# A change to a kernel

A Trainium2 kernel in Tile for eight cores. Each change is traced through the code before it is run; then its result is given, and at the end why.

## The inputs

From the reference program:

~~~python
D_MODEL = 2048
BATCH = 1
SEQ = 512
DEPTH = 1
SGU_WIDTH = D_MODEL // 2
SGU_CHUNK = 128
SGU_GROUPS = 8
SGU_GROUP_DIM = SGU_WIDTH // SGU_GROUPS
HY_WIDTH = D_MODEL // 2
HY_ORDER = 2
HY_SHORT = 3
HY_EMB = 33
HY_BANDS = (HY_EMB - 1) // 2
HY_FILTER_HIDDEN = 64
HY_DIRS = 2
HY_DECAY_TARGET = 1e-2
HY_FAST_DECAY = 0.3
HY_SLOW_DECAY = 1.5
HY_FILTER_INIT_SCALE = 0.05
N_BRANCHES = 2
D_FF = 4 * D_MODEL
IN_WIDTH = 2 * SGU_WIDTH + (HY_ORDER + 1) * HY_WIDTH + N_BRANCHES * D_MODEL
N_MOD = 6
DEEPNORM_ALPHA = (2.0 * DEPTH) ** 0.25
DEEPNORM_BETA = (8.0 * DEPTH) ** -0.25
LN_EPS = 1e-5
kernel_name = "hybrid_gmlp_hyena_deepnorm_adaln_block"
~~~

The reference program's inputs, by name, type and shape, before any split over the cores:

~~~text
x: bfloat16 [1, 512, 2048]
c: bfloat16 [1, 2048]
w_ada: bfloat16 [1, 2048, 12288]
b_ada: bfloat16 [1, 12288]
w_in: bfloat16 [1, 2048, 9216]
b_in: bfloat16 [1, 9216]
sgu_ln_g: bfloat16 [1, 1024]
sgu_ln_b: bfloat16 [1, 1024]
sgu_w: bfloat16 [1, 8, 128, 128]
sgu_b: bfloat16 [1, 8, 128]
hy_conv_w: bfloat16 [1, 3, 3072]
hy_conv_b: bfloat16 [1, 3072]
hy_w1: bfloat16 [1, 33, 64]
hy_b1: bfloat16 [1, 64]
hy_w2: bfloat16 [1, 64, 64]
hy_b2: bfloat16 [1, 64]
hy_freq: bfloat16 [1, 64]
hy_w3: bfloat16 [1, 64, 4096]
hy_skip: bfloat16 [1, 2, 1024]
w_branch_a: bfloat16 [1, 1024, 2048]
w_branch_b: bfloat16 [1, 1024, 2048]
w_o: bfloat16 [1, 2048, 2048]
b_o: bfloat16 [1, 2048]
ln1_g: bfloat16 [1, 2048]
ln1_b: bfloat16 [1, 2048]
w_m1: bfloat16 [1, 2048, 8192]
b_m1: bfloat16 [1, 8192]
w_m2: bfloat16 [1, 8192, 2048]
b_m2: bfloat16 [1, 2048]
ln2_g: bfloat16 [1, 2048]
ln2_b: bfloat16 [1, 2048]
~~~

## The kernel

This version passes the check below. Parts that the changes do not touch are left out, as marked.

~~~python
import math
import ml_dtypes
import numpy as np
import concourse.bass as bass
import concourse.tile as tile
from concourse import mybir
BF = mybir.dt.bfloat16
F32 = mybir.dt.float32
ACT = mybir.ActivationFunctionType
ALU = mybir.AluOpType
AX = mybir.AxisListType
GROUPS = [list(range(8))]
AXES = ("core_a", "core_b", "hbm")
L = 512
ALPHA = 2.0 ** 0.25
EPS = 1e-5
MAGIC = 1.5 * 2.0 ** 23
def input_shard_spec():
    return {
        "x": (None, None, AXES),
        "c": (None, AXES),
        "w_ada": (None, AXES, None),
# ... lines 23 to 38 left out
def _split3(a):
    a = a.astype(np.float32)
    hi = a.astype(ml_dtypes.bfloat16)
    r = a - hi.astype(np.float32)
    mid = r.astype(ml_dtypes.bfloat16)
    lo = (r - mid.astype(np.float32)).astype(ml_dtypes.bfloat16)
    return hi, mid, lo
def _tiles(m):
    return np.ascontiguousarray(m.reshape(4, 128, m.shape[1]).transpose(1, 0, 2))
# ... lines 48 to 53 left out
    dft = np.stack([_tiles(np.cos(half)), _tiles(np.sin(half))], 1).astype(bf)
# ... lines 55 to 63 left out
    eye = np.eye(128, dtype=np.float32)
    return dict(dft=dft, kdft=kdft, feats=np.ascontiguousarray(feats), win=win, eye=eye.astype(bf))
def kernel(tc, ins, outs):
    nc = tc.nc
    class Ordered:
        def __init__(self, eng, names):
            self.eng, self.names = eng, names
        def __getattr__(self, n):
            f = getattr(self.eng, n)
            if n not in self.names:
                return f
            return lambda *a, **k: tc.keep_in_program_order(f(*a, **k))
# ... lines 76 to 79 left out
    K = {n: nc.inline_tensor(a, name="const_" + n) for n, a in _constants().items()}
    I = {n: a for n, a in ins.items()}
    out = outs[0]
    pid = nc.sync.partition_id()
    dma = Ordered(nc.sync, ("dma_start",)).dma_start
    with tc.sbuf_pool(name="sb", bufs=1) as sb, tc.psum_pool(name="ps", bufs=1) as pp:
        def T(shape, dt=F32, name=None, tag=None):
            return sb.tile(list(shape), dt, name=name, tag=tag or name)
        def acc(name):
            return pp.tile([128, 512], F32, name=name, tag="acc", bufs=3)
        def ch(name):
            return pp.tile([128, 512], F32, name=name, tag="ch", bufs=3)
        turn = [0]
        def any_acc(name):
            turn[0] += 1
            return (acc, ch)[turn[0] % 2](name)
        def sm(name, shape=(128, 512), dt=F32):
            return pp.tile(list(shape), dt, name=name, tag="sm", bufs=2)
        def block(outs_, n, name):
            return tc.collective(replica_groups=GROUPS, shared_outs=outs_, sems=n, stream=name)
        def send(cc, i, dst, src, sync, pat):
            inc = cc.remote_dma_broadcast_einops(dst, src, remote_sem=cc.sems[i], repeat=pat)
            tc.keep_in_program_order(cc.last_trigger)
            cc.wait_inc(cc.sems[i], inc, acquire=[sync])
        def xchg(dst, src, pat, name):
            with block([dst], 1, name) as cc:
                send(cc, 0, dst, src, cc.shared_outs[0], pat)
        crow = T([2, 128], BF, "crow")
        s.dma_start(out=crow[:], in_=I["c"][0, :].rearrange("(a b) -> a b", b=128))
# ... lines 109 to 112 left out
        eye = T([128, 128], BF, "eye")
        dma(out=eye[:], in_=K["eye"][:, :])
# ... lines 115 to 119 left out
        rowsb = T([15, 128], BF, "rowsb")
# ... lines 121 to 123 left out
        dma(out=feats[:], in_=K["feats"][:, :, :])
        w1 = T([33, 64], BF, "w1")
        dma(out=w1[:], in_=I["hy_w1"][0])
# ... lines 127 to 129 left out
        dma(out=w2r[:], in_=I["hy_w2"][0])
        wina = T([128, 16 * 1152], BF, "wina", tag="RB")
        win = wina[:, 0:16 * 640].rearrange("p (k g c) -> p k g c", k=16, c=128)
        wgt = wina[:, 16 * 640:16 * 1152].rearrange("p (g k c) -> p g k c", g=2, c=256)
# ... lines 134 to 136 left out
        KS = [2 * r + j for j in range(2) for r in range(8)]
        def load_win(k):
            dma(out=win[:, k], in_=w5[k * 128:(k + 1) * 128, :, bass.ds(pid * 128, 128)])
# ... lines 140 to 142 left out
        dma(out=w3[:], in_=I["hy_w3"][0].rearrange("h (g c) -> h g c", c=1024)[:, :, bass.ds(pid * 128, 128)])
        wind = T([128, 4, 128], BF, "wind", tag="a2")
        dma(out=wind[:], in_=K["win"][:, :].rearrange("(n p) c -> p n c", p=128)[:, :, bass.ds(pid * 128, 128)])
        skr = T([1, 2, 128], BF, "skr")
        dma(out=skr[:], in_=I["hy_skip"][:, :, :])
        ct = T([128, 16384], BF, "ct")
        xall = ct[:, 0:8192].rearrange("p (r j f) -> p r j f", r=8, j=2)
        wo = ct[:, 8192:12288].rearrange("p (k c) -> p k c", c=256)
        gt = ct[:, 12288:14336].rearrange("p (n a c) -> p n a c", n=4, c=128)
        spec = ct[:, 14336:16384].rearrange("p (k i o c) -> p k i o c", k=4, i=2, o=2)
        et = T([128, 16384], BF, "et")
        kdft = et[:, 0:4096].rearrange("p (i n f) -> p i n f", i=2, n=4)
        dft = et[:, 4096:8192].rearrange("p (i n f) -> p i n f", i=2, n=4)
        yall = [et[:, 0:4096].rearrange("p (r f) -> p r f", r=8), et[:, 8192:12288].rearrange("p (r f) -> p r f", r=8)]
# ... lines 157 to 168 left out
        mods = T([128, 96], F32, "mods")
        def modpart(lo, hi, wsl, nm, mid=(-1, None)):
            n = hi - lo
            pm = sm("pm" + nm)
            for q in range(n):
                if q == mid[0]:
                    mid[1]()
                for j in range(2):
                    pe.matmul(pm[:, q:q + 1], wsl(j, q), csil[:, j:j + 1], start=(j == 0), stop=(j == 1))
            part = T([128, n], F32, "mpart" + nm)
            v.tensor_copy(part[:], pm[:, 0:n])
            return part
        def modsum(al, lo, hi):
            v.tensor_reduce(mods[:, lo:hi], al.rearrange("p r f -> p f r"), AX.X, ALU.add)
            v.tensor_tensor(mods[:, lo:hi], mods[:, lo:hi], badc[:, lo:hi], ALU.add)
        pb = sm("pb", (128, 96), BF)
        badc = T([128, 96], F32, "badc")
        def bias():
            pe.transpose(pb[:], badar[:], eye[0:96, 0:96])
            v.tensor_copy(badc[:], pb[:])
# ... lines 189 to 213 left out
        sgw = T([128, 128], BF, "sgw")
        small.append(lambda: dma(out=sgw[:], in_=I["sgu_w"][0, 0]))
        lbrb = T([1, 128], BF, "lbrb")
        small.append(lambda: dma(out=lbrb[:], in_=I["sgu_ln_b"][:, :]))
        sbrb = T([1, 128], BF, "sbrb")
# ... lines 219 to 223 left out
        dma(out=kdft, in_=K["kdft"][:, :, :, :])
        dma(out=dft, in_=K["dft"][:, :, :, :])
# ... lines 226 to 232 left out
        lrow = T([32, 128], BF, "lrow")
        dma(out=lrow[0:16, :], in_=I["ln1_g"][0, :].rearrange("(a b) -> a b", b=128))
        dma(out=lrow[16:32, :], in_=I["ln1_b"][0, :].rearrange("(a b) -> a b", b=128))
        dma(out=wba, in_=I["w_branch_a"][0].rearrange("(k p) c -> p k c", p=128))
        dma(out=wbb, in_=I["w_branch_b"][0].rearrange("(k p) c -> p k c", p=128))
        rt = T([128, 16384], BF, "rt")
        wada2 = rt[:].rearrange("p (b j c) -> p b j c", b=4, j=2)
        wm1 = rt[:].rearrange("p (b k c) -> p b k c", b=4, k=16)
        l2r = T([128, 3, 256], BF, "l2r")
        def load_late():
            for i in range(4):
                dma(out=wada2[:, i], in_=wav[:, :, 4096 + i * 2048:6144 + i * 2048])
            for j, n in enumerate(("ln2_g", "ln2_b", "b_m2")):
                dma(out=l2r[:, j, :], in_=I[n][:, :].to_broadcast([128, 256]))
# ... lines 247 to 253 left out
        def sin_layer(p_in, b, nm):
            y = T([64, 512], F32, "sy" + nm, tag=f"q{b}")
            v.tensor_scalar(y[:], p_in, fb[:, 2:3], fb[:, b:b + 1], ALU.mult, ALU.add)
            n = T([64, 512], F32, "sn" + nm, tag="q2")
            v.tensor_scalar(n[:], y[:], MAGIC, MAGIC, ALU.add, ALU.subtract)
            v.tensor_tensor(y[:], y[:], n[:], ALU.subtract)
            return y
# ... lines 261 to 271 left out
        xf = xall.rearrange("p r j f -> p (r j) f")
        def modulate(i):
            k = KS[i]
            v.tensor_scalar(xf[:, k, :], xf[:, k, :], sc1p[:, k:k + 1], mods[:, k:k + 1], ALU.mult, ALU.add)
        ones = T([128, 128], BF, "ones")
        v.memset(ones[:], 1.0)
        onesf = T([1, 128], F32, "onesf")
        v.memset(onesf[:], 1.0)
        pacc = {g: (ch if g > 1 else acc)(f"pin{g}") for g in range(5)}
        def inproj(i):
            k = KS[i]
            for g in (2, 3, 4, 0):
                pe.matmul(pacc[g][:], win[:, k, g, :], xf[:, k, :], start=(i == 0), stop=(i == 15))
            for n in range(4):
                pe.matmul(pacc[1][:, n * 128:(n + 1) * 128], xf[:, k, n * 128:(n + 1) * 128], win[:, k, 1, :],
                          start=(i == 0 and n == 0), stop=False, skip_group_check=True)
        for i in range(3):
            modulate(i)
        p2 = sm("p2")
        pe.matmul(p2[0:64, :], w2[:], h1[:], start=True, stop=True)
        y2 = sin_layer(p2[0:64, :], 1, "2")
        h2f = T([64, 512], BF, "h2f", tag="a4")
        s.activation(h2f[:], y2[:], ACT.Sin, scale=6.283185)
        for i in range(3, 8):
            modulate(i)
        w3p = T([64, 2, 2, 128], BF, "w3p", tag="a3")
        for i in range(6):
            inproj(i)
        v.tensor_tensor(w3p[:, 0], w3[:, 0:2], w3[:, 2:4], ALU.add)
        v.tensor_tensor(w3p[:, 1], w3[:, 0:2], w3[:, 2:4], ALU.subtract)
        def filt(n):
            p = sm(f"pg{n}")
            pe.matmul(p[:], h2f[:, n * 128:(n + 1) * 128], w3p[:].rearrange("h a b c -> h (a b c)"), start=True, stop=True)
            v.tensor_tensor(gt[:, n], p[:].rearrange("p (a c) -> p a c", c=128),
                            wind[:, n, :].unsqueeze(1).to_broadcast([128, 4, 128]), ALU.mult)
            if n == 0:
                v.scalar_tensor_tensor(gt[0:1, 0, 0:2, :], skr[:], 1.0 / 512.0, gt[0:1, 0, 0:2, :], ALU.mult, ALU.add)
        for i in range(6, 16):
            if i >= 8:
                modulate(i)
            inproj(i)
            if i in (8, 9, 10, 11):
                filt(i - 8)
            if i == 13:
                cola = T([128, 21], F32, "cola")
                pra = sm("pra", (128, 21), BF)
                pe.transpose(pra[:], rowsa[:], eye[0:21, 0:21])
                v.tensor_copy(cola[:], pra[:])
        for n in range(4):
            pe.matmul(pacc[1][:, n * 128:(n + 1) * 128], ones[0:1, :], vbr[:], start=False, stop=(n == 3), skip_group_check=True)
        zc = T([128, 3, 512], BF, "zc", tag="SZ")
        zps = [T([128, 514], F32, f"zp{g}", tag=f"z{g}") for g in range(3)]
        c0s = [T([128, 512], F32, f"cv{g}", tag=f"q{g}") for g in range(3)]
# ... lines 325 to 327 left out
        def conv_a(g):
            s.activation(zps[g][:, 1:513], pacc[2 + g][:], ACT.Identity, bias=cola[:, 2 + g:3 + g])
            s.activation(c0s[g][:], zps[g][:, 0:512], ACT.Identity, bias=cola[:, 18 + g:19 + g], scale=cola[:, 9 + g:10 + g])
        def conv_v(g):
            zp, c0 = zps[g], c0s[g]
            v.scalar_tensor_tensor(c0[:], zp[:, 1:513], cola[:, 12 + g:13 + g], c0[:], ALU.mult, ALU.add)
            v.scalar_tensor_tensor(zc[:, g, :], zp[:, 2:514], cola[:, 15 + g:16 + g], c0[:], ALU.mult, ALU.add)
        def spectrum(kt):
            p = sm(f"psp{kt}")
            for ri in range(2):
                for n in range(4):
                    pe.matmul(p[:, ri * 256:(ri + 1) * 256], kdft[:, ri, n, kt * 128:(kt + 1) * 128],
                              gt[:, n, 2 * ri:2 * ri + 2, :].rearrange("p a c -> p (a c)"), start=(n == 0), stop=(n == 3))
            s.copy(spec[:, kt].rearrange("p a b c -> p (a b c)"), p[:])
        ut = T([128, 4, 128], BF, "ut0", tag="b0")
        x1t = T([128, 4, 128], BF, "x1t", tag="b1")
        def tok_major(src, dst):
            p = sm(f"pzt{src}", (128, 512), BF)
            for n in range(4):
                pe.transpose(p[:, n * 128:(n + 1) * 128], zc[:, src, n * 128:(n + 1) * 128], eye[:])
            v.tensor_copy(dst[:].rearrange("p n c -> p (n c)"), p[:])
# ... lines 349 to 358 left out
        uT = T([128, 512], BF, "uT", tag="a0")
        vg = T([128, 4, 128], F32, "vg", tag="q5")
        vst = T([128, 8], F32, "vst")
        vsq = T([128, 128], F32, "vsq")
        for n in range(4):
            s.activation(vg[:, n, :], pacc[1][:, n * 128:(n + 1) * 128], ACT.Gelu, accum_out=vst[:, n:n + 1])
        s.activation(uT[:], pacc[0][:], ACT.Gelu, bias=cola[:, 0:1])
        for n in range(4):
            s.activation(vsq[:], vg[:, n, :], ACT.Square, accum_out=vst[:, 4 + n:5 + n])
        vsa = T([128, 8, 8], F32, "vsa")
        xchg(vsa[:], vst[:], "R p f -> S p R f", "vs")
        yfs = [T([128, 4, 128], BF, f"yf{i}", tag=("b3", "a1")[i]) for i in range(2)]
        def forward(o, u):
            pf = [ch(f"pf{o}{i}") for i in range(2)]
            for i in range(2):
                for kt in range(4):
                    for n in range(4):
                        pe.matmul(pf[i][:, kt * 128:(kt + 1) * 128], dft[:, i, n, kt * 128:(kt + 1) * 128], u[:, n, :],
                                  start=(n == 0), stop=(n == 3))
            return pf
        def product(o, pf):
            uc = pf[0][:].rearrange("p (k c) -> p k c", c=128)
            us = pf[1][:].rearrange("p (k c) -> p k c", c=128)
            kr = spec[:, :, 0, o, :]
            ki = spec[:, :, 1, o, :]
            tmp = [T([128, 4, 128], F32, f"ct{i}", tag=f"q{i}") for i in range(4)]
            v.tensor_tensor(tmp[0][:], uc, kr, ALU.mult)
            v.tensor_tensor(tmp[3][:], uc, ki, ALU.mult)
            v.tensor_tensor(tmp[1][:], us, ki, ALU.mult)
            v.tensor_tensor(yfs[0][:], tmp[0][:], tmp[1][:], ALU.add)
            v.tensor_tensor(tmp[2][:], us, kr, ALU.mult)
            v.tensor_tensor(yfs[1][:], tmp[2][:], tmp[3][:], ALU.subtract)
        gates = [[T([128, 512], BF, f"gate{g}{j}") for j in range(2)] for g in range(2)]
        pgt = {}
        def gate(g, j, k0, k1):
            if k0 == 0:
                pgt[g, j] = acc(f"pgt{g}{j}")
            p = pgt[g, j]
            for k in range(k0, k1):
                pe.matmul(p[:], wgt[:, g, k, j * 128:(j + 1) * 128], xf[:, k, :], start=(k == 0), stop=(k == 15))
            if k1 == 16:
                s.activation(gates[g][j][:], p[:], ACT.Sigmoid, bias=cola[:, 5 + 2 * g + j:6 + 2 * g + j])
        pf = forward(0, ut)
        conv_v(2)
        tok_major(1, x1t)
        product(0, pf)
        v.tensor_copy(wada2[0:1, 0, 0, 0:1], vst[0:1, 0:1])
        load_late()
        gate(0, 0, 0, 16)
        pi = ch("pi0")
        for n in range(4):
            for i in range(2):
                for kt in range(4):
                    pe.matmul(pi[:, n * 128:(n + 1) * 128], dft[:, i, kt, n * 128:(n + 1) * 128], yfs[i][:, kt, :],
                              start=(i == 0 and kt == 0), stop=(i == 1 and kt == 3))
        ut1 = T([128, 4, 128], BF, "ut1", tag="b2")
        v.tensor_tensor(ut1[:].rearrange("p n c -> p (n c)"), pi[:], x1t[:].rearrange("p n c -> p (n c)"), ALU.mult)
        prw = sm("prw", (128, 16), BF)
        pe.transpose(prw[:, 0:15], rowsb[:], eye[0:15, 0:15])
        colb = T([128, 15], F32, "colb")
        v.tensor_copy(colb[:], prw[:, 0:15])
        pwt = sm("pwt", (128, 128), BF)
        pe.transpose(pwt[:], sgw[:], eye[:])
        wsT = T([128, 128], BF, "wsT")
        v.tensor_copy(wsT[:], pwt[:])
        gate(0, 1, 0, 8)
        pf = forward(1, ut1)
        product(1, pf)
        prs = sm("prs")
        pe.matmul(prs[0:1, 0:128], ones[:, 0:1], wsT[:], start=True, stop=True)
        rsr = T([1, 128], F32, "rsr", tag="vsq")
        v.tensor_copy(rsr[:], prs[0:1, 0:128])
        lbr = T([1, 128], F32, "lbr")
        v.tensor_copy(lbr[:], lbrb[:])
        gate(0, 1, 8, 16)
        prb = sm("prb")
        pe.matmul(prb[:, 0:128], lbr[:], rsr[:], start=True, stop=False)
        pe.matmul(prb[:, 0:128], ones[0:1, :], sbrb[:], start=False, stop=True)
        rb = T([128, 128], F32, "rb")
        v.tensor_copy(rb[:], prb[:, 0:128])
        vs = T([128, 8], F32, "vs")
        v.tensor_reduce(vs[:], vsa[:].rearrange("p r f -> p f r"), AX.X, ALU.add)
        v.tensor_scalar(vs[:], vs[:], 1.0 / 1024.0, None, ALU.mult)
        vm2 = T([128, 4], F32, "vm2")
        v.tensor_tensor(vm2[:], vs[:, 0:4], vs[:, 0:4], ALU.mult)
        v.tensor_tensor(vm2[:], vs[:, 4:8], vm2[:], ALU.subtract)
        vr = T([128, 4], F32, "vr")
        v.tensor_scalar(vm2[:], vm2[:], EPS, None, ALU.add)
        s.activation(vm2[:], vm2[:], ACT.Sqrt)
        v.reciprocal(vr[:], vm2[:])
        vn = T([128, 4, 128], BF, "vn", tag="a2")
        for n in range(4):
            v.tensor_scalar(vn[:, n, :], vg[:, n, :], vs[:, n:n + 1], vr[:, n:n + 1], ALU.subtract, ALU.mult)
        gate(1, 0, 0, 8)
        pi = ch("pi1")
        for i in range(2):
            for kt in range(4):
                pe.matmul(pi[:], yfs[i][:, kt, :], dft[:, i, kt, :], start=(i == 0 and kt == 0), stop=(i == 1 and kt == 3))
        pmx = sm("pmx")
        for n in range(4):
            pe.matmul(pmx[:, n * 128:(n + 1) * 128], vn[:, n, :], wsT[:], start=True, stop=True)
        mx = T([128, 4, 128], F32, "mx", tag="q4")
        v.scalar_tensor_tensor(mx[:], pmx[:].rearrange("p (n q) -> p n q", q=128), colb[:, 0:1],
                               rb[:].unsqueeze(1).to_broadcast([128, 4, 128]), ALU.mult, ALU.add)
        ya = T([128, 512], BF, "ya", tag="a3")
        v.tensor_tensor(ya[:], mx[:].rearrange("p n q -> p (n q)"), uT[:], ALU.mult)
        xchg(yall[0], ya[:], "R p f -> S p R f", "ya")
        yb = T([128, 512], BF, "yb", tag="b4")
        v.tensor_tensor(yb[:], pi[:], zc[:, 2, :], ALU.mult)
        xchg(yall[1], yb[:], "R p f -> S p R f", "yb")
        v.tensor_copy(wo[0:1, 0, 0:1], yb[0:1, 0:1])
        dma(out=wo, in_=I["w_o"][0].rearrange("(k p) c -> p k c", p=128))
        gate(1, 0, 8, 16)
        gate(1, 1, 0, 16)
        mpb = modpart(32, 80, lambda j, q: wada2[:, q // 16, j, q % 16 * 128:(q % 16 + 1) * 128], "b")
        malb = T([128, 8, 48], F32, "malb", tag="mal")
        xchg(malb[:], mpb[:], "R p f -> S p R f", "mb")
        mixall = ct[:, 0:8192].rearrange("p (h r j f) -> p h r j f", h=2, r=8, j=2)
        qall = T([128, 2, 8, 2, 258], BF, "qall", tag="RD")
        stall = T([8, 2, 2, 512], BF, "stall", tag="SZ")
        malg = T([128, 8, 16], F32, "malg")
        ta = T([128, 2, 512], F32, "ta", tag="RJ")
        m1v = I["w_m1"][0].rearrange("(k p) c -> p k c", p=128)
        m2v = I["w_m2"][0].rearrange("(r f p) c -> p f r c", r=8, f=8)
        wm2 = et[:].rearrange("p (f r c) -> p f r c", f=8, r=8)
        def load_wm1(c):
            for q in range(2):
                dma(out=wm1[:, c, 8 * q:8 * q + 8, :], in_=m1v[:, 8 * q:8 * q + 8, c * 256:(c + 1) * 256])
        load_wm1(0)
        def bra(h):
            hs = slice(h * 256, (h + 1) * 256)
            for j in range(2):
                p = acc(f"pa{h}{j}")
                for k in range(8):
                    pe.matmul(p[:, 0:256], wba[:, k, j * 128:(j + 1) * 128], yall[0][:, k, hs], start=(k == 0), stop=(k == 7))
                v.tensor_tensor(ta[:, j, hs], p[:, 0:256], gates[0][j][:, hs], ALU.mult)
        plr = sm("plr", (128, 32), BF)
        pe.transpose(plr[:], lrow[:], eye[0:32, 0:32])
        lng = T([128, 32], F32, "lng")
        v.tensor_copy(lng[:], plr[:])
        bra(0)
        pidv = nc.vector.partition_id()
        own = T([128, 4, 2], F32, "own")
        gall = T([128, 16], F32, "gall")
        ball = T([128, 16], F32, "ball")
        gown = T([128, 2], F32, "gown")
        gbo = T([128, 2], F32, "gbo")
        with block([mixall, qall[:], stall[:], malg[:]], 11, "mid") as cc:
            for h in range(2):
                hs = slice(h * 256, (h + 1) * 256)
                for j in range(2):
                    mix = T([128, 256], BF, f"mix{h}{j}", tag=f"b{2 * h + j}")
                    p = ch(f"pbh{h}{j}")
                    for k in range(8):
                        pe.matmul(p[:, 0:256], wbb[:, k, j * 128:(j + 1) * 128], yall[1][:, k, hs], start=(k == 0), stop=(k == 7))
                    tb = T([128, 256], F32, f"tb{j}", tag=("a2", "a4")[j])
                    v.tensor_tensor(tb[:], p[:, 0:256], gates[1][j][:, hs], ALU.mult)
                    v.tensor_tensor(mix[:], tb[:], ta[:, j, hs], ALU.add)
                    send(cc, 2 * h + j, mixall[:, h, :, j, :], mix[:], mixall[:, h, :, j, :], "R p f -> S p R f")
# ... lines 518 to 535 left out
            def project(h, j):
# ... lines 537 to 539 left out
                for i, k in enumerate(KS):
                    pe.matmul(p[:, 0:256], wo[:, k, j * 128:(j + 1) * 128], mixall[:, h, k // 2, k % 2, :], start=(i == 0), stop=(i == 15))
                t = T([128, 256], F32, f"tr{j}", tag=("a2", "a4")[j])
                s.activation(t[:], p[:, 0:256], ACT.Identity, bias=gbo[:, j:j + 1], scale=own[:, 0, j:j + 1])
                v.scalar_tensor_tensor(r1[:, j, hs], xto[:, j, hs], ALPHA, t[:], ALU.mult, ALU.add)
                s.activation(q[:], r1[:, j, hs], ACT.Copy, scale=gown[:, j:j + 1])
                v.tensor_copy(rbf[:, j, hs], r1[:, j, hs])
                s.activation(rsq[:, j, hs], r1[:, j, hs], ACT.Square)
                send(cc, 4 + 2 * h + j, qall[:, h, :, j, 0:256], q[:], qall[:, h, :, j, :], "R p f -> S p R f")
                if (h, j) != (1, 1):
                    c = 1 + 2 * h + j
                    v.tensor_copy(wm1[0:1, c, 0:16:8, 0:1], q[0:1, 0:2].unsqueeze(2))
                    load_wm1(c)
            def sums(h):
                hs = slice(h * 256, (h + 1) * 256)
                pst = sm(f"pst{h}")
                for i, t in ((0, rbf), (1, rsq)):
                    for j in range(2):
                        pe.matmul(pst[0:1, i * 256:(i + 1) * 256], ones[:, 0:1], t[:, j, hs], start=(j == 0), stop=(j == 1))
                st = T([1, 2, 512], BF, f"st{h}")
                v.tensor_copy(st[:, 0, :], pst[0:1, :])
                v.tensor_tensor(st[:, 1, :], pst[0:1, :], st[:, 0, :], ALU.subtract)
                send(cc, 8 + h, stall[:, h], st[:], stall[:, h], "R p a f -> S (R p) a f")
# ... lines 563 to 567 left out
            def up(h, f):
                n = 258 if h == 0 else 256
                p = any_acc(f"pm1{h}{f}")
                for i, k in enumerate(KS):
                    pe.matmul(p[:, 0:n], wm1[:, f // 2, k, f % 2 * 128:f % 2 * 128 + 128], qall[:, h, k // 2, k % 2, 0:n],
                              start=(i == 0), stop=(i == 15))
                return p
# ... lines 575 to 585 left out
        fall = [fall0[:], ct[:].rearrange("p (f r c) -> p f r c", f=8, r=8)]
        ftb = T([128, 4, 256], BF, "ftb", tag="q1")
        def stats(h):
            hs = slice(h * 256, (h + 1) * 256)
            ps = sm(f"pstb{h}")
            for i in range(2):
                pe.matmul(ps[:], ones[0:8, :], stall[:, h, i, :], start=(i == 0), stop=(i == 1))
            v.tensor_scalar(mub[:, hs], ps[:, 0:256], 1.0 / 2048.0, None, ALU.mult)
            v.tensor_tensor(var[:, hs], mub[:, hs], mub[:, hs], ALU.mult)
            v.scalar_tensor_tensor(var[:, hs], ps[:, 256:512], 1.0 / 2048.0, var[:, hs], ALU.mult, ALU.subtract)
            v.tensor_scalar(var[:, hs], var[:, hs], EPS, None, ALU.add)
            s.activation(std[:, hs], var[:, hs], ACT.Sqrt)
        def tok_scale(h):
            hs = slice(h * 256, (h + 1) * 256)
            pr2 = sm(f"pr2{h}")
            for n in range(2):
                pe.matmul(pr2[:, n:n + 1], rstd[0:1, h * 256 + n * 128:h * 256 + (n + 1) * 128], onesf[0:1, 0:1], start=True, stop=True)
            v.tensor_copy(rst2[:, 2 * h:2 * h + 2], pr2[:, 0:2])
            v.tensor_tensor(rst2[:, 2 * h:2 * h + 2], rst2[:, 2 * h:2 * h + 2], rst2[:, 2 * h:2 * h + 2], ALU.mult)
# ... lines 605 to 607 left out
        gbm2 = T([128, 256], F32, "gbm2", tag="gate01")
        x1 = T([128, 2, 512], BF, "x1", tag="q2")
        lg = T([128, 2, 2], F32, "lg")
        def g2_rows():
            for j in range(2):
                v.tensor_scalar(dg[:, j, :], eye[:], own[:, 3, j:j + 1], None, ALU.mult)
            v.tensor_copy(dgh[:, 0], dg[:])
            v.tensor_tensor(dgh[:, 1], dg[:], dgh[:, 0], ALU.subtract)
            pg2 = sm("pg2")
            for i in range(2):
                pe.matmul(pg2[:, 0:256], ones[:], dgh[:, i].rearrange("p j c -> p (j c)"), start=(i == 0), stop=(i == 1))
            v.tensor_copy(g2b[:], pg2[:, 0:256])
            v.tensor_tensor(gbm2[:], g2b[:], l2r[:, 2, :], ALU.mult)
            v.tensor_scalar(lg[:, 0, :], colb[:, 3:5], ALPHA, None, ALU.mult)
            v.tensor_scalar(lg[:, 1, :], colb[:, 5:7], ALPHA, None, ALU.mult)
        def residual(h, j):
            hs = slice(h * 256, (h + 1) * 256)
            v.tensor_tensor(r1[:, j, hs], r1[:, j, hs], mub[:, hs], ALU.subtract)
            v.tensor_tensor(r1[:, j, hs], r1[:, j, hs], rstd[:, hs], ALU.mult)
            v.tensor_scalar(x1[:, j, hs], r1[:, j, hs], lg[:, 0, j:j + 1], lg[:, 1, j:j + 1], ALU.mult, ALU.add)
        with block(fall, 16, "ffn") as cc:
            for h in range(2):
                hs = slice(h * 256, (h + 1) * 256)
                for f in range(8):
# ... lines 632 to 635 left out
                    if h == 0:
                        v.tensor_scalar(gb[:, f, 0:1], p[:, 256:257], -1.0, None, ALU.mult)
                        v.tensor_tensor(gb[:, f, 1:2], p[:, 257:258], colb[:, 7 + f:8 + f], ALU.add)
                    a = T([128, 256], F32, f"fa{f % 2}", tag=("a2", "a4")[f % 2])
                    v.scalar_tensor_tensor(a[:], mub[:, hs], gb[:, f, 0:1], p[:, 0:256], ALU.mult, ALU.add)
                    v.scalar_tensor_tensor(a[:], std[:, hs], gb[:, f, 1:2], a[:], ALU.mult, ALU.add)
                    ft = T([128, 256], BF, f"ft{f}", tag=("b4", "a3", "b0", "b1")[f])[:] if f < 4 else ftb[:, f - 4, :]
                    v.scalar_tensor_tensor(ft, a[:], 0.0, a[:], ALU.max, ALU.mult)
                    send(cc, 8 * h + f, fall[h][:, f], ft, fall[h][:, f], "R p f -> S p R f")
                    if h == 0:
                        v.tensor_copy(wm2[0:1, f, 0, 0:1], ft[0:1, 0:1])
                        dma(out=wm2[:, f], in_=m2v[:, f])
                    if f == 3:
                        v.reciprocal(rstd[:, hs], std[:, hs])
                    if f == 4:
                        tok_scale(h)
                        if h == 0:
                            g2_rows()
                    if f in (5, 6):
                        residual(h, f - 5)
        base = T([128, 4, 256], F32, "base", tag="RJ")
        oall = T([128, 4, 8, 256], BF, "oall", tag="RD")
        sall = T([128, 4, 8, 2], F32, "sall")
        with block([oall[:], sall[:]], 8, "out") as cc:
            for n in range(4):
                p = any_acc(f"pm2{n}")
                fo = fall[n // 2][:, :, :, (n % 2) * 128:(n % 2) * 128 + 128]
                for f in range(8):
                    for r in range(8):
                        pe.matmul(p[:, 0:256], fo[:, f, r, :], wm2[:, f, r, :], start=(f == 0 and r == 0), stop=(f == 7 and r == 7))
                    if n == 0 and f < 4:
                        px = sm(f"px1{f}", (128, 256), BF)
                        for j in range(2):
                            pe.transpose(px[:, j * 128:(j + 1) * 128], x1[:, j, f * 128:(f + 1) * 128], eye[:])
                        v.tensor_tensor(base[:, f, :], px[:], gbm2[:], ALU.add)
                r2 = T([128, 256], F32, f"r2_{n % 2}", tag=("gate10", "a0")[n % 2])
                s2 = T([128, 2], F32, f"s2_{n % 2}")
                r2s = T([128, 256], F32, f"r2s{n % 2}", tag=("gate11", "a1")[n % 2])
                v.scalar_tensor_tensor(r2[:], p[:, 0:256], rst2[:, n:n + 1], g2b[:], ALU.mult, ALU.mult)
                v.tensor_tensor(r2[:], r2[:], base[:, n, :], ALU.add)
                v.tensor_reduce(s2[:, 0:1], r2[:], AX.X, ALU.add)
                s.activation(r2s[:], r2[:], ACT.Square, accum_out=s2[:, 1:2])
                send(cc, n, sall[:, n], s2[:], sall[:, n], "R p f -> S p R f")
                m2 = T([128, 4], F32, f"m2_{n % 2}")
                v.tensor_reduce(m2[:, 0:2], sall[:, n].rearrange("p r f -> p f r"), AX.X, ALU.add)
                v.tensor_scalar(m2[:, 0:2], m2[:, 0:2], 1.0 / 2048.0, None, ALU.mult)
                v.tensor_tensor(m2[:, 2:3], m2[:, 0:1], m2[:, 0:1], ALU.mult)
                v.tensor_tensor(m2[:, 2:3], m2[:, 1:2], m2[:, 2:3], ALU.subtract)
                v.tensor_scalar(m2[:, 2:3], m2[:, 2:3], EPS, None, ALU.add)
                s.activation(m2[:, 2:3], m2[:, 2:3], ACT.Sqrt)
                v.reciprocal(m2[:, 3:4], m2[:, 2:3])
                v.scalar_tensor_tensor(r2[:], r2[:], m2[:, 0:1], l2r[:, 0, :], ALU.subtract, ALU.mult)
                yo = T([128, 256], BF, f"yo{n % 2}", tag=f"b{2 + n % 2}")
                v.scalar_tensor_tensor(yo[:], r2[:], m2[:, 3:4], l2r[:, 1, :], ALU.mult, ALU.add)
                send(cc, 4 + n, oall[:, n], yo[:], oall[:, n], "R p f -> S p R f")
                dma(out=out[0][n * 128:(n + 1) * 128, :], in_=oall[:, n].rearrange("p r c -> p (r c)"))
~~~

## The check

Each version is built for the chip and then run in the instruction-level simulator with its race detector on. The run must end, and the outputs must be finite and agree with the reference within bounds. A version can fail by a data race, a semaphore race, a deadlock, NaN or inf, wrong values, a read of memory that it has not written, or a refusal by the build. The simulator fills memory that was never written with NaN and refuses most reads of bytes that still belong to an earlier tile. Tile gives a tile its slot at its first write; tiles of one tag take their slots in the order in which the code first writes them, while other ready work may be reordered; a deadlock over slots is found when the kernel is built. The race detector takes semaphore waits and drains, with what follows from them, as order. Queue order serves between TensorE's matmuls and transposes, except in the row-tile case below; on another engine it does not order a compute instruction's write after an earlier compute instruction's read, whatever the distance. It also counts as data races, when nothing orders them, two engines on one PSUM bank and 32-partition quadrant, reads included; two matmuls from different row tiles of one tiling mode into one bank and quadrant; and two Pool instructions in which different Q7 cores both read or both write the same 16 partitions, the cores being counted from each operand's start partition. A wait on an engine's compute instruction covers its earlier compute instructions. Most reads of SBUF or PSUM bytes last written under another tensor's name are refused, padding included.

## Change 1, to the kernel above

~~~diff
--- before.py
+++ after.py
@@ -1,4 +1,6 @@
 import math
+from contextlib import contextmanager
+from types import SimpleNamespace
 import ml_dtypes
 import numpy as np
 import concourse.bass as bass
@@ -95,8 +97,12 @@
             return (acc, ch)[turn[0] % 2](name)
         def sm(name, shape=(128, 512), dt=F32):
             return pp.tile(list(shape), dt, name=name, tag="sm", bufs=2)
+        @contextmanager
         def block(outs_, n, name):
-            return tc.collective(replica_groups=GROUPS, shared_outs=outs_, sems=n, stream=name)
+            with tc.collective(replica_groups=GROUPS, shared_outs=outs_, sems=n, stream=name) as cc:
+                for sig in cc.barrier_signals:
+                    tc.keep_in_program_order(SimpleNamespace(ins=sig))
+                yield cc
         def send(cc, i, dst, src, sync, pat):
             inc = cc.remote_dma_broadcast_einops(dst, src, remote_sem=cc.sems[i], repeat=pat)
             tc.keep_in_program_order(cc.last_trigger)
@@ -285,17 +291,19 @@
             for n in range(4):
                 pe.matmul(pacc[1][:, n * 128:(n + 1) * 128], xf[:, k, n * 128:(n + 1) * 128], win[:, k, 1, :],
                           start=(i == 0 and n == 0), stop=False, skip_group_check=True)
-        for i in range(3):
+        for i in range(6):
             modulate(i)
+        for i in range(2):
+            inproj(i)
         p2 = sm("p2")
         pe.matmul(p2[0:64, :], w2[:], h1[:], start=True, stop=True)
         y2 = sin_layer(p2[0:64, :], 1, "2")
         h2f = T([64, 512], BF, "h2f", tag="a4")
         s.activation(h2f[:], y2[:], ACT.Sin, scale=6.283185)
-        for i in range(3, 8):
+        for i in range(6, 8):
             modulate(i)
         w3p = T([64, 2, 2, 128], BF, "w3p", tag="a3")
-        for i in range(6):
+        for i in range(2, 8):
             inproj(i)
         v.tensor_tensor(w3p[:, 0], w3[:, 0:2], w3[:, 2:4], ALU.add)
         v.tensor_tensor(w3p[:, 1], w3[:, 0:2], w3[:, 2:4], ALU.subtract)
@@ -306,12 +314,12 @@
                             wind[:, n, :].unsqueeze(1).to_broadcast([128, 4, 128]), ALU.mult)
             if n == 0:
                 v.scalar_tensor_tensor(gt[0:1, 0, 0:2, :], skr[:], 1.0 / 512.0, gt[0:1, 0, 0:2, :], ALU.mult, ALU.add)
-        for i in range(6, 16):
-            if i >= 8:
-                modulate(i)
+        for i in range(8, 16):
+            modulate(i)
+        for i in range(8, 16):
             inproj(i)
-            if i in (8, 9, 10, 11):
-                filt(i - 8)
+            if i in (9, 10, 11, 12):
+                filt(i - 9)
             if i == 13:
                 cola = T([128, 21], F32, "cola")
                 pra = sm("pra", (128, 21), BF)
@@ -366,113 +374,113 @@
         for n in range(4):
             s.activation(vsq[:], vg[:, n, :], ACT.Square, accum_out=vst[:, 4 + n:5 + n])
         vsa = T([128, 8, 8], F32, "vsa")
-        xchg(vsa[:], vst[:], "R p f -> S p R f", "vs")
-        yfs = [T([128, 4, 128], BF, f"yf{i}", tag=("b3", "a1")[i]) for i in range(2)]
-        def forward(o, u):
-            pf = [ch(f"pf{o}{i}") for i in range(2)]
+        with block([vsa[:], yall[0], yall[1]], 3, "y") as cc:
+            send(cc, 0, vsa[:], vst[:], vsa[:], "R p f -> S p R f")
+            yfs = [T([128, 4, 128], BF, f"yf{i}", tag=("b3", "a1")[i]) for i in range(2)]
+            def forward(o, u):
+                pf = [ch(f"pf{o}{i}") for i in range(2)]
+                for i in range(2):
+                    for kt in range(4):
+                        for n in range(4):
+                            pe.matmul(pf[i][:, kt * 128:(kt + 1) * 128], dft[:, i, n, kt * 128:(kt + 1) * 128], u[:, n, :],
+                                      start=(n == 0), stop=(n == 3))
+                return pf
+            def product(o, pf):
+                uc = pf[0][:].rearrange("p (k c) -> p k c", c=128)
+                us = pf[1][:].rearrange("p (k c) -> p k c", c=128)
+                kr = spec[:, :, 0, o, :]
+                ki = spec[:, :, 1, o, :]
+                tmp = [T([128, 4, 128], F32, f"ct{i}", tag=f"q{i}") for i in range(4)]
+                v.tensor_tensor(tmp[0][:], uc, kr, ALU.mult)
+                v.tensor_tensor(tmp[3][:], uc, ki, ALU.mult)
+                v.tensor_tensor(tmp[1][:], us, ki, ALU.mult)
+                v.tensor_tensor(yfs[0][:], tmp[0][:], tmp[1][:], ALU.add)
+                v.tensor_tensor(tmp[2][:], us, kr, ALU.mult)
+                v.tensor_tensor(yfs[1][:], tmp[2][:], tmp[3][:], ALU.subtract)
+            gates = [[T([128, 512], BF, f"gate{g}{j}") for j in range(2)] for g in range(2)]
+            pgt = {}
+            def gate(g, j, k0, k1):
+                if k0 == 0:
+                    pgt[g, j] = acc(f"pgt{g}{j}")
+                p = pgt[g, j]
+                for k in range(k0, k1):
+                    pe.matmul(p[:], wgt[:, g, k, j * 128:(j + 1) * 128], xf[:, k, :], start=(k == 0), stop=(k == 15))
+                if k1 == 16:
+                    s.activation(gates[g][j][:], p[:], ACT.Sigmoid, bias=cola[:, 5 + 2 * g + j:6 + 2 * g + j])
+            pf = forward(0, ut)
+            conv_v(2)
+            tok_major(1, x1t)
+            product(0, pf)
+            v.tensor_copy(wada2[0:1, 0, 0, 0:1], vst[0:1, 0:1])
+            load_late()
+            gate(0, 0, 0, 16)
+            pi = ch("pi0")
+            for n in range(4):
+                for i in range(2):
+                    for kt in range(4):
+                        pe.matmul(pi[:, n * 128:(n + 1) * 128], dft[:, i, kt, n * 128:(n + 1) * 128], yfs[i][:, kt, :],
+                                  start=(i == 0 and kt == 0), stop=(i == 1 and kt == 3))
+            ut1 = T([128, 4, 128], BF, "ut1", tag="b2")
+            v.tensor_tensor(ut1[:].rearrange("p n c -> p (n c)"), pi[:], x1t[:].rearrange("p n c -> p (n c)"), ALU.mult)
+            prw = sm("prw", (128, 16), BF)
+            pe.transpose(prw[:, 0:15], rowsb[:], eye[0:15, 0:15])
+            colb = T([128, 15], F32, "colb")
+            v.tensor_copy(colb[:], prw[:, 0:15])
+            pwt = sm("pwt", (128, 128), BF)
+            pe.transpose(pwt[:], sgw[:], eye[:])
+            wsT = T([128, 128], BF, "wsT")
+            v.tensor_copy(wsT[:], pwt[:])
+            gate(0, 1, 0, 8)
+            pf = forward(1, ut1)
+            product(1, pf)
+            prs = sm("prs")
+            pe.matmul(prs[0:1, 0:128], ones[:, 0:1], wsT[:], start=True, stop=True)
+            rsr = T([1, 128], F32, "rsr", tag="vsq")
+            v.tensor_copy(rsr[:], prs[0:1, 0:128])
+            lbr = T([1, 128], F32, "lbr")
+            v.tensor_copy(lbr[:], lbrb[:])
+            gate(0, 1, 8, 16)
+            prb = sm("prb")
+            pe.matmul(prb[:, 0:128], lbr[:], rsr[:], start=True, stop=False)
+            pe.matmul(prb[:, 0:128], ones[0:1, :], sbrb[:], start=False, stop=True)
+            rb = T([128, 128], F32, "rb")
+            v.tensor_copy(rb[:], prb[:, 0:128])
+            vs = T([128, 8], F32, "vs")
+            v.tensor_reduce(vs[:], vsa[:].rearrange("p r f -> p f r"), AX.X, ALU.add)
+            v.tensor_scalar(vs[:], vs[:], 1.0 / 1024.0, None, ALU.mult)
+            vm2 = T([128, 4], F32, "vm2")
+            v.tensor_tensor(vm2[:], vs[:, 0:4], vs[:, 0:4], ALU.mult)
+            v.tensor_tensor(vm2[:], vs[:, 4:8], vm2[:], ALU.subtract)
+            vr = T([128, 4], F32, "vr")
+            v.tensor_scalar(vm2[:], vm2[:], EPS, None, ALU.add)
+            s.activation(vm2[:], vm2[:], ACT.Sqrt)
+            v.reciprocal(vr[:], vm2[:])
+            vn = T([128, 4, 128], BF, "vn", tag="a2")
+            for n in range(4):
+                v.tensor_scalar(vn[:, n, :], vg[:, n, :], vs[:, n:n + 1], vr[:, n:n + 1], ALU.subtract, ALU.mult)
+            gate(1, 0, 0, 8)
+            pi = ch("pi1")
             for i in range(2):
                 for kt in range(4):
-                    for n in range(4):
-                        pe.matmul(pf[i][:, kt * 128:(kt + 1) * 128], dft[:, i, n, kt * 128:(kt + 1) * 128], u[:, n, :],
-                                  start=(n == 0), stop=(n == 3))
-            return pf
-        def product(o, pf):
-            uc = pf[0][:].rearrange("p (k c) -> p k c", c=128)
-            us = pf[1][:].rearrange("p (k c) -> p k c", c=128)
-            kr = spec[:, :, 0, o, :]
-            ki = spec[:, :, 1, o, :]
-            tmp = [T([128, 4, 128], F32, f"ct{i}", tag=f"q{i}") for i in range(4)]
-            v.tensor_tensor(tmp[0][:], uc, kr, ALU.mult)
-            v.tensor_tensor(tmp[3][:], uc, ki, ALU.mult)
-            v.tensor_tensor(tmp[1][:], us, ki, ALU.mult)
-            v.tensor_tensor(yfs[0][:], tmp[0][:], tmp[1][:], ALU.add)
-            v.tensor_tensor(tmp[2][:], us, kr, ALU.mult)
-            v.tensor_tensor(yfs[1][:], tmp[2][:], tmp[3][:], ALU.subtract)
-        gates = [[T([128, 512], BF, f"gate{g}{j}") for j in range(2)] for g in range(2)]
-        pgt = {}
-        def gate(g, j, k0, k1):
-            if k0 == 0:
-                pgt[g, j] = acc(f"pgt{g}{j}")
-            p = pgt[g, j]
-            for k in range(k0, k1):
-                pe.matmul(p[:], wgt[:, g, k, j * 128:(j + 1) * 128], xf[:, k, :], start=(k == 0), stop=(k == 15))
-            if k1 == 16:
-                s.activation(gates[g][j][:], p[:], ACT.Sigmoid, bias=cola[:, 5 + 2 * g + j:6 + 2 * g + j])
-        pf = forward(0, ut)
-        conv_v(2)
-        tok_major(1, x1t)
-        product(0, pf)
-        v.tensor_copy(wada2[0:1, 0, 0, 0:1], vst[0:1, 0:1])
-        load_late()
-        gate(0, 0, 0, 16)
-        pi = ch("pi0")
-        for n in range(4):
-            for i in range(2):
-                for kt in range(4):
-                    pe.matmul(pi[:, n * 128:(n + 1) * 128], dft[:, i, kt, n * 128:(n + 1) * 128], yfs[i][:, kt, :],
-                              start=(i == 0 and kt == 0), stop=(i == 1 and kt == 3))
-        ut1 = T([128, 4, 128], BF, "ut1", tag="b2")
-        v.tensor_tensor(ut1[:].rearrange("p n c -> p (n c)"), pi[:], x1t[:].rearrange("p n c -> p (n c)"), ALU.mult)
-        prw = sm("prw", (128, 16), BF)
-        pe.transpose(prw[:, 0:15], rowsb[:], eye[0:15, 0:15])
-        colb = T([128, 15], F32, "colb")
-        v.tensor_copy(colb[:], prw[:, 0:15])
-        pwt = sm("pwt", (128, 128), BF)
-        pe.transpose(pwt[:], sgw[:], eye[:])
-        wsT = T([128, 128], BF, "wsT")
-        v.tensor_copy(wsT[:], pwt[:])
-        gate(0, 1, 0, 8)
-        pf = forward(1, ut1)
-        product(1, pf)
-        prs = sm("prs")
-        pe.matmul(prs[0:1, 0:128], ones[:, 0:1], wsT[:], start=True, stop=True)
-        rsr = T([1, 128], F32, "rsr", tag="vsq")
-        v.tensor_copy(rsr[:], prs[0:1, 0:128])
-        lbr = T([1, 128], F32, "lbr")
-        v.tensor_copy(lbr[:], lbrb[:])
-        gate(0, 1, 8, 16)
-        prb = sm("prb")
-        pe.matmul(prb[:, 0:128], lbr[:], rsr[:], start=True, stop=False)
-        pe.matmul(prb[:, 0:128], ones[0:1, :], sbrb[:], start=False, stop=True)
-        rb = T([128, 128], F32, "rb")
-        v.tensor_copy(rb[:], prb[:, 0:128])
-        vs = T([128, 8], F32, "vs")
-        v.tensor_reduce(vs[:], vsa[:].rearrange("p r f -> p f r"), AX.X, ALU.add)
-        v.tensor_scalar(vs[:], vs[:], 1.0 / 1024.0, None, ALU.mult)
-        vm2 = T([128, 4], F32, "vm2")
-        v.tensor_tensor(vm2[:], vs[:, 0:4], vs[:, 0:4], ALU.mult)
-        v.tensor_tensor(vm2[:], vs[:, 4:8], vm2[:], ALU.subtract)
-        vr = T([128, 4], F32, "vr")
-        v.tensor_scalar(vm2[:], vm2[:], EPS, None, ALU.add)
-        s.activation(vm2[:], vm2[:], ACT.Sqrt)
-        v.reciprocal(vr[:], vm2[:])
-        vn = T([128, 4, 128], BF, "vn", tag="a2")
-        for n in range(4):
-            v.tensor_scalar(vn[:, n, :], vg[:, n, :], vs[:, n:n + 1], vr[:, n:n + 1], ALU.subtract, ALU.mult)
-        gate(1, 0, 0, 8)
-        pi = ch("pi1")
-        for i in range(2):
-            for kt in range(4):
-                pe.matmul(pi[:], yfs[i][:, kt, :], dft[:, i, kt, :], start=(i == 0 and kt == 0), stop=(i == 1 and kt == 3))
-        pmx = sm("pmx")
-        for n in range(4):
-            pe.matmul(pmx[:, n * 128:(n + 1) * 128], vn[:, n, :], wsT[:], start=True, stop=True)
-        mx = T([128, 4, 128], F32, "mx", tag="q4")
-        v.scalar_tensor_tensor(mx[:], pmx[:].rearrange("p (n q) -> p n q", q=128), colb[:, 0:1],
-                               rb[:].unsqueeze(1).to_broadcast([128, 4, 128]), ALU.mult, ALU.add)
-        ya = T([128, 512], BF, "ya", tag="a3")
-        v.tensor_tensor(ya[:], mx[:].rearrange("p n q -> p (n q)"), uT[:], ALU.mult)
-        xchg(yall[0], ya[:], "R p f -> S p R f", "ya")
-        yb = T([128, 512], BF, "yb", tag="b4")
-        v.tensor_tensor(yb[:], pi[:], zc[:, 2, :], ALU.mult)
-        xchg(yall[1], yb[:], "R p f -> S p R f", "yb")
-        v.tensor_copy(wo[0:1, 0, 0:1], yb[0:1, 0:1])
-        dma(out=wo, in_=I["w_o"][0].rearrange("(k p) c -> p k c", p=128))
+                    pe.matmul(pi[:], yfs[i][:, kt, :], dft[:, i, kt, :], start=(i == 0 and kt == 0), stop=(i == 1 and kt == 3))
+            pmx = sm("pmx")
+            for n in range(4):
+                pe.matmul(pmx[:, n * 128:(n + 1) * 128], vn[:, n, :], wsT[:], start=True, stop=True)
+            mx = T([128, 4, 128], F32, "mx", tag="q4")
+            v.scalar_tensor_tensor(mx[:], pmx[:].rearrange("p (n q) -> p n q", q=128), colb[:, 0:1],
+                                   rb[:].unsqueeze(1).to_broadcast([128, 4, 128]), ALU.mult, ALU.add)
+            ya = T([128, 512], BF, "ya", tag="a3")
+            v.tensor_tensor(ya[:], mx[:].rearrange("p n q -> p (n q)"), uT[:], ALU.mult)
+            send(cc, 1, yall[0], ya[:], yall[0], "R p f -> S p R f")
+            yb = T([128, 512], BF, "yb", tag="b4")
+            v.tensor_tensor(yb[:], pi[:], zc[:, 2, :], ALU.mult)
+            send(cc, 2, yall[1], yb[:], yall[1], "R p f -> S p R f")
+            v.tensor_copy(wo[0:1, 0, 0:1], yb[0:1, 0:1])
+            dma(out=wo, in_=I["w_o"][0].rearrange("(k p) c -> p k c", p=128))
         gate(1, 0, 8, 16)
         gate(1, 1, 0, 16)
         mpb = modpart(32, 80, lambda j, q: wada2[:, q // 16, j, q % 16 * 128:(q % 16 + 1) * 128], "b")
         malb = T([128, 8, 48], F32, "malb", tag="mal")
-        xchg(malb[:], mpb[:], "R p f -> S p R f", "mb")
         mixall = ct[:, 0:8192].rearrange("p (h r j f) -> p h r j f", h=2, r=8, j=2)
         qall = T([128, 2, 8, 2, 258], BF, "qall", tag="RD")
         stall = T([8, 2, 2, 512], BF, "stall", tag="SZ")
@@ -484,7 +492,6 @@
         def load_wm1(c):
             for q in range(2):
                 dma(out=wm1[:, c, 8 * q:8 * q + 8, :], in_=m1v[:, 8 * q:8 * q + 8, c * 256:(c + 1) * 256])
-        load_wm1(0)
         def bra(h):
             hs = slice(h * 256, (h + 1) * 256)
             for j in range(2):
@@ -492,18 +499,21 @@
                 for k in range(8):
                     pe.matmul(p[:, 0:256], wba[:, k, j * 128:(j + 1) * 128], yall[0][:, k, hs], start=(k == 0), stop=(k == 7))
                 v.tensor_tensor(ta[:, j, hs], p[:, 0:256], gates[0][j][:, hs], ALU.mult)
-        plr = sm("plr", (128, 32), BF)
-        pe.transpose(plr[:], lrow[:], eye[0:32, 0:32])
         lng = T([128, 32], F32, "lng")
-        v.tensor_copy(lng[:], plr[:])
-        bra(0)
         pidv = nc.vector.partition_id()
         own = T([128, 4, 2], F32, "own")
         gall = T([128, 16], F32, "gall")
         ball = T([128, 16], F32, "ball")
         gown = T([128, 2], F32, "gown")
         gbo = T([128, 2], F32, "gbo")
-        with block([mixall, qall[:], stall[:], malg[:]], 11, "mid") as cc:
+        with block([mixall, qall[:], stall[:], malg[:], malb[:]], 12, "mid") as cc:
+            send(cc, 11, malb[:], mpb[:], malb[:], "R p f -> S p R f")
+            load_wm1(0)
+            load_wm1(1)
+            plr = sm("plr", (128, 32), BF)
+            pe.transpose(plr[:], lrow[:], eye[0:32, 0:32])
+            v.tensor_copy(lng[:], plr[:])
+            bra(0)
             for h in range(2):
                 hs = slice(h * 256, (h + 1) * 256)
                 for j in range(2):
@@ -546,8 +556,8 @@
                 v.tensor_copy(rbf[:, j, hs], r1[:, j, hs])
                 s.activation(rsq[:, j, hs], r1[:, j, hs], ACT.Square)
                 send(cc, 4 + 2 * h + j, qall[:, h, :, j, 0:256], q[:], qall[:, h, :, j, :], "R p f -> S p R f")
-                if (h, j) != (1, 1):
-                    c = 1 + 2 * h + j
+                if h == 1:
+                    c = 2 + j
                     v.tensor_copy(wm1[0:1, c, 0:16:8, 0:1], q[0:1, 0:2].unsqueeze(2))
                     load_wm1(c)
             def sums(h):
@@ -608,24 +618,26 @@
         gbm2 = T([128, 256], F32, "gbm2", tag="gate01")
         x1 = T([128, 2, 512], BF, "x1", tag="q2")
         lg = T([128, 2, 2], F32, "lg")
-        def g2_rows():
+        def g2_diag():
+            v.tensor_scalar(lg[:, 0, :], colb[:, 3:5], ALPHA, None, ALU.mult)
+            v.tensor_scalar(lg[:, 1, :], colb[:, 5:7], ALPHA, None, ALU.mult)
             for j in range(2):
                 v.tensor_scalar(dg[:, j, :], eye[:], own[:, 3, j:j + 1], None, ALU.mult)
             v.tensor_copy(dgh[:, 0], dg[:])
             v.tensor_tensor(dgh[:, 1], dg[:], dgh[:, 0], ALU.subtract)
+        def g2_rows():
             pg2 = sm("pg2")
             for i in range(2):
                 pe.matmul(pg2[:, 0:256], ones[:], dgh[:, i].rearrange("p j c -> p (j c)"), start=(i == 0), stop=(i == 1))
             v.tensor_copy(g2b[:], pg2[:, 0:256])
             v.tensor_tensor(gbm2[:], g2b[:], l2r[:, 2, :], ALU.mult)
-            v.tensor_scalar(lg[:, 0, :], colb[:, 3:5], ALPHA, None, ALU.mult)
-            v.tensor_scalar(lg[:, 1, :], colb[:, 5:7], ALPHA, None, ALU.mult)
         def residual(h, j):
             hs = slice(h * 256, (h + 1) * 256)
             v.tensor_tensor(r1[:, j, hs], r1[:, j, hs], mub[:, hs], ALU.subtract)
             v.tensor_tensor(r1[:, j, hs], r1[:, j, hs], rstd[:, hs], ALU.mult)
             v.tensor_scalar(x1[:, j, hs], r1[:, j, hs], lg[:, 0, j:j + 1], lg[:, 1, j:j + 1], ALU.mult, ALU.add)
-        with block(fall, 16, "ffn") as cc:
+        sall = [T([128, 8, 2], F32, f"sall{n}") for n in range(4)]
+        with block(fall + [sall[0][:]], 17, "ffn") as cc:
             for h in range(2):
                 hs = slice(h * 256, (h + 1) * 256)
                 for f in range(8):
@@ -640,24 +652,25 @@
                     v.scalar_tensor_tensor(a[:], mub[:, hs], gb[:, f, 0:1], p[:, 0:256], ALU.mult, ALU.add)
                     v.scalar_tensor_tensor(a[:], std[:, hs], gb[:, f, 1:2], a[:], ALU.mult, ALU.add)
                     ft = T([128, 256], BF, f"ft{f}", tag=("b4", "a3", "b0", "b1")[f])[:] if f < 4 else ftb[:, f - 4, :]
-                    v.scalar_tensor_tensor(ft, a[:], 0.0, a[:], ALU.max, ALU.mult)
+                    s.activation(a[:], a[:], ACT.Relu)
+                    s.activation(ft, a[:], ACT.Square)
                     send(cc, 8 * h + f, fall[h][:, f], ft, fall[h][:, f], "R p f -> S p R f")
                     if h == 0:
                         v.tensor_copy(wm2[0:1, f, 0, 0:1], ft[0:1, 0:1])
                         dma(out=wm2[:, f], in_=m2v[:, f])
                     if f == 3:
                         v.reciprocal(rstd[:, hs], std[:, hs])
-                    if f == 4:
+                    if f == 4 and h == 0:
+                        g2_diag()
+                    if f == 6:
                         tok_scale(h)
                         if h == 0:
                             g2_rows()
                     if f in (5, 6):
                         residual(h, f - 5)
-        base = T([128, 4, 256], F32, "base", tag="RJ")
-        oall = T([128, 4, 8, 256], BF, "oall", tag="RD")
-        sall = T([128, 4, 8, 2], F32, "sall")
-        with block([oall[:], sall[:]], 8, "out") as cc:
-            for n in range(4):
+            base = T([128, 4, 256], F32, "base", tag="RJ")
+            oall = T([128, 4, 8, 256], BF, "oall", tag="RD")
+            def down(n):
                 p = any_acc(f"pm2{n}")
                 fo = fall[n // 2][:, :, :, (n % 2) * 128:(n % 2) * 128 + 128]
                 for f in range(8):
@@ -675,9 +688,10 @@
                 v.tensor_tensor(r2[:], r2[:], base[:, n, :], ALU.add)
                 v.tensor_reduce(s2[:, 0:1], r2[:], AX.X, ALU.add)
                 s.activation(r2s[:], r2[:], ACT.Square, accum_out=s2[:, 1:2])
-                send(cc, n, sall[:, n], s2[:], sall[:, n], "R p f -> S p R f")
+                return r2, s2
+            def norm(n, r2):
                 m2 = T([128, 4], F32, f"m2_{n % 2}")
-                v.tensor_reduce(m2[:, 0:2], sall[:, n].rearrange("p r f -> p f r"), AX.X, ALU.add)
+                v.tensor_reduce(m2[:, 0:2], sall[n][:].rearrange("p r f -> p f r"), AX.X, ALU.add)
                 v.tensor_scalar(m2[:, 0:2], m2[:, 0:2], 1.0 / 2048.0, None, ALU.mult)
                 v.tensor_tensor(m2[:, 2:3], m2[:, 0:1], m2[:, 0:1], ALU.mult)
                 v.tensor_tensor(m2[:, 2:3], m2[:, 1:2], m2[:, 2:3], ALU.subtract)
@@ -687,5 +701,15 @@
                 v.scalar_tensor_tensor(r2[:], r2[:], m2[:, 0:1], l2r[:, 0, :], ALU.subtract, ALU.mult)
                 yo = T([128, 256], BF, f"yo{n % 2}", tag=f"b{2 + n % 2}")
                 v.scalar_tensor_tensor(yo[:], r2[:], m2[:, 3:4], l2r[:, 1, :], ALU.mult, ALU.add)
+                return yo
+            r2, s2 = down(0)
+            send(cc, 16, sall[0][:], s2[:], sall[0][:], "R p f -> S p R f")
+            yo = norm(0, r2)
+        with block([oall[:]] + [sall[n][:] for n in range(1, 4)], 8, "out") as cc:
+            for n in range(4):
+                if n:
+                    r2, s2 = down(n)
+                    send(cc, n, sall[n][:], s2[:], sall[n][:], "R p f -> S p R f")
+                    yo = norm(n, r2)
                 send(cc, 4 + n, oall[:, n], yo[:], oall[:, n], "R p f -> S p R f")
                 dma(out=out[0][n * 128:(n + 1) * 128, :], in_=oall[:, n].rearrange("p r c -> p (r c)"))
~~~

### Trace

1. Hunks in order.
 - Imports: `contextmanager`, `SimpleNamespace`.
 - `block` becomes a generator that passes each of `cc.barrier_signals` to `tc.keep_in_program_order`.
 - Input projection: six `modulate` and two `inproj` come before `p2` (tag `sm`); modulates 8..15 come before inprojs 8..15; `filt` moves to trips 9..12.
 - Blocks `vs`, `ya`, `yb` merge into `y` with 3 semaphores over `vsa`, `yall[0]`, `yall[1]`.
 - Block `mb` moves into `mid` (12 semaphores, index 11). `load_wm1(0)`, `plr` and `bra(0)` move inside it, and `load_wm1(1)` moves up behind `load_wm1(0)`; chunks 2 and 3 load at `project(1, j)`.
 - `g2_rows` is split; `lg` goes to `g2_diag` at f == 4; `tok_scale` and `g2_rows` go to f == 6.
 - `sall` becomes four tiles; `ffn` has 17 semaphores; `down(0)` and `norm(0)` run in `ffn`.
 - The square of the relu moves from VectorE to two ScalarE activations.

2. Projection order. `KS` is 0,2,..,14,1,3,..,15. `modulate(i)` rewrites `xf[:, KS[i], :]` and `inproj(i)` reads that slice. The new calls are modulate 0..5, inproj 0,1, modulate 6,7, inproj 2..7, modulate 8..15, inproj 8..15. Each index occurs once and every modulate precedes its inproj. `start` stays on i == 0 and `stop` on i == 15. In the `pacc[1]` bank only (i == 0, n == 0) starts, and the four bias matmuls still follow. That agrees with the Trainium skill's PSUM page: one first-matmul flag clears the bank, and later disjoint columns overwrite or add. `p2` lies in an `sm` bank, so its `start=True` clears no bits of `pacc`. This order closes.

3. Can `filt` now meet a missing operand or slot? It reads `h2f`, written after `p2`, and `w3p`, written after `inproj(7)` and before trip 8. Trips 9, 10, 11, 12 give n = 0..3, all four parts of `gt`. At i == 13 `pra` takes an `sm` bank. With two slots the order is p2, pg0, pg1, pg2, pg3, pra; each is read by one VectorE operation that waits on nothing later. The eight modulates ahead of them on VectorE depend only on `xf` and the modulation columns. No cycle.

4. Block `y`: peers may now write `yall[0]` (`et` columns 0..4095) and `yall[1]` (8192..12287) from its entry on. Does any local instruction inside the block use those columns? `kdft` covers 0..4095 and is read only in `spectrum`. Inside the block the printed calls include `forward`, `conv_v`, `tok_major`, `product`, `gate`, `load_late` and `send`; none calls `spectrum`, and `product(0, pf)` already needs a part of `spec` from each of the four `kt`, so the spectrum calls precede entry (some in lines left out). `forward` and the inverse use `dft`, columns 4096..8191, disjoint. The place of `wba`/`wbb` is in omitted lines; both are read in `mid` beside `yall[1]`, so they cannot share its columns. The buffer question closes by column range.

5. Are the arrivals consumed correctly in `y`? `send(cc, 0, ...)` acquires `vsa`, then `v.tensor_reduce(vs[:], vsa...)` reads it. Sends 1 and 2 acquire `yall[0]` and `yall[1]`; `bra` and the `pbh` matmuls read them later, in `mid`. Indices 0, 1, 2 fit three semaphores, one per transfer, so no increment of another send can meet a wait. The moved body otherwise keeps its order.

6. Could ordered barrier signals hang? A signal may now stand behind earlier kept instructions, such as a send trigger. For `mid`, the nearest earlier triggers are those of `y`; from the peers they need the `y` signals, which every core places before its `y` triggers, and from send 1 on also the `vsa` data of the peers' send 0. All cores have the same sequence, so the edges run forward in program order. A cycle would need a signal whose output is released by a later instruction. For `mid`: `mixall` needs the gate reads of `xf`, all before; `stall` (tag `SZ`) needs the `zc` read that makes `yb`, before; `malb` waits on earlier holders of `mal`. For `out`: `oall` (tag `RD`) needs the `up` reads of `qall`, all before `down(0)`. No backward edge in the printed lines.

7. `mid` indices: 0..3 for mix, 4..7 for q, 8 and 9 for stats, 11 for `malb`. Index 10 is evidently `malg`'s, in omitted lines, since the count was 11 before. Index 11 is legal at count 12. `mpb` is written before the block opens. `lng` is still written in the block from `plr`.

8. `wm1` aliases `wada2`: chunk c is 16·256 = 4096 columns, and `wada2[:, b]` is 2·2048 = 4096 columns, so c matches b. `mpb` has 48 columns, q // 16 being 0, 1, 2. Its matmuls precede `load_wm1(0)` and `load_wm1(1)`, and the tracked overlap makes those loads wait. Chunk 2 loads at project(1,0), chunk 3 at project(1,1), later than before. `up` reads chunk f // 2; f = 0..3 use the early ones. Any `up` call in lines left out with f ≥ 4 before project(1,0) cannot be seen; the printed `ffn` use comes after all projects. `project` is partly left out too.

9. `ffn` row work. `lg` is written at f == 4, before `residual` at f == 5. `rstd` is written at f == 3; `tok_scale` reads it at f == 6, and outside `tok_scale` `rst2` is first read in `down`. `dgh` now lives from f == 4 to f == 6, across the first write of `x1` (tag `q2`) at f == 5. Does `dgh` share that tag? Its declaration is left out, so this cannot be decided. `g2b` and `gbm2` are written before `down(0)` uses them.

10. ScalarE: `s.activation(a[:], a[:], ACT.Relu)` then `Square` into bf16 `ft`. max(a,0)·a equals relu(a)², with the intermediate in fp32, so values agree. Operands are SBUF. The Trainium skill requires a semaphore for a same-engine read after write; the framework generates dependencies on `a`. The next writer of tag `a2` or `a4` is VectorE, which waits for the Square read. The VectorE marker copy from `ft` waits on ScalarE likewise.

11. Tail. Send 16 uses `sall[0]`, the 17th semaphore. `down(0)` reads `fall[0]`, `wm2`, `x1`, `base`: fall[0] was acquired at h == 0, `wm2` loaded per f = 0..7, `x1` complete after h == 1, f == 6. `norm(0)` reads `sall[0]` after its acquire. In `out`, n == 0 sends 4; n = 1..3 send n then 4+n; index 0 is unused and nothing waits on it. `r2_0`, `s2_0`, `yo0` are reused at n == 2, after their readers. `r2` is 256·4 = 1024 bytes, equal to a gate tile of 512·2. `ct` columns in `fall[1]` remain until down(3). Closed.

12. Weighing. Nothing printed reaches a fault. The riskiest new access is the early opening of `et` columns to peers in `y`; it closes on `dft` at columns 4096..8191 being the only part of `et` used there. Residual doubts are the signal ordering and `dgh`'s hidden tag, both deadlock shaped. The forecast is a pass.

Verdict before the run: it passes the check (chance of passing: 75 in 100).

### Result

The version passed the check.

## Why change 1 passed

A near version read memory that it had not written, or went out of bounds:

~~~text
concourse.bass_interp.WorkerFailure: Worker process crashed during simulation: 1 (exit code 1), 2 (exit code 1), 3 (exit code 1), 4 (exit code 1), 5 (exit code 1), 6 (exit code 1), 7 (exit code 1), 8 (exit code 1)
Worker 1 raised RuntimeError: Attempt to read data for sbuf tensor lg_1302 (id: 138) accessed memory that's uninitialized
(The other workers' errors are in this exception's `raised`, and on stderr.)
~~~

From that version to this one:

~~~diff
--- before.py
+++ after.py
@@ -620,4 +620,6 @@
         lg = T([128, 2, 2], F32, "lg")
         def g2_diag():
+            v.tensor_scalar(lg[:, 0, :], colb[:, 3:5], ALPHA, None, ALU.mult)
+            v.tensor_scalar(lg[:, 1, :], colb[:, 5:7], ALPHA, None, ALU.mult)
             for j in range(2):
                 v.tensor_scalar(dg[:, j, :], eye[:], own[:, 3, j:j + 1], None, ALU.mult)
@@ -630,6 +632,4 @@
             v.tensor_copy(g2b[:], pg2[:, 0:256])
             v.tensor_tensor(gbm2[:], g2b[:], l2r[:, 2, :], ALU.mult)
-            v.tensor_scalar(lg[:, 0, :], colb[:, 3:5], ALPHA, None, ALU.mult)
-            v.tensor_scalar(lg[:, 1, :], colb[:, 5:7], ALPHA, None, ALU.mult)
         def residual(h, j):
             hs = slice(h * 256, (h + 1) * 256)
~~~

Part of the row work moved later within `ffn`, from f == 4 to f == 6, and the writes of `lg` must not move with it. `residual` reads `lg[:, 0, j:j + 1]` and `lg[:, 1, j:j + 1]`. It is called under `if f in (5, 6)`, so its first call is h == 0, f == 5, j == 0.

`g2_rows` now runs at f == 6. The passing version writes both halves of `lg` in `g2_diag`, called under `if f == 4 and h == 0`. VectorE therefore has a write traced one trip ahead of the first read. `g2_diag` needs only `colb[:, 3:5]` and `colb[:, 5:7]` for it, written back in block `y`.

The near version left the two `lg` lines in `g2_rows`. At f == 5, `residual(0, 0)` then read `lg` before any write. The message says so: "sbuf tensor lg_1302 ... accessed memory that's uninitialized". Dependency tracking could not help, since at the point of that read no write had yet been traced.

The rule is the check's: a VectorE read of SBUF memory not yet written, as here of `lg`, is refused, and the simulator names the tile. In the kernel before change 1, `g2_rows` ran whole at f == 4, so the same lines were early enough there.

On a chip. No chip run of this version is shown, and a pass in the simulator leaves that open.

The trace in hindsight. The forecast was right. Step 9 decided it: "`lg` is written at f == 4, before `residual` at f == 5". Step 12 nevertheless ranked the `et` columns as the riskiest access and did not mention `lg`.

Step 7 is false in "`lng` is still written in the block": before the change that copy stood ahead of the `mid` block and now stands inside it, with no harm.

Steps 4, 7 (index 10), 8 and 9 leaned partly on left-out lines. The pass settles for the simulator that the ordered signals of step 6 caused no deadlock, that the hidden tag of `dgh` in step 9 caused none, and that no unseen `up` call in step 8 spoiled the result.

To carry over. When a helper is split and its halves are called at different trips of a loop, list each tile it writes and check that the write stays in the half that runs before that tile's first read, here `lg` at f == 5.
